# A change to a kernel

A Trainium2 kernel in Tile for eight cores. Each change is traced through the code before it is run; then its result is given, and at the end why.

## The inputs

From the reference program:

~~~python
D_MODEL = 1024
BATCH = 1
SEQ = 2048
DEPTH = 1
S5_WIDTH = D_MODEL
S5_GROUP = 16
S5_GROUPS = S5_WIDTH // S5_GROUP
S5_STATE = 64
SSD_HEAD_DIM = 64
SSD_WIDTH = D_MODEL
SSD_HEADS = SSD_WIDTH // SSD_HEAD_DIM
SSD_GROUPS = 2
SSD_STATE = 128
SSD_CONV = 4
SSD_CHUNK = 128
SSD_CONV_DIM = SSD_WIDTH + 2 * SSD_GROUPS * SSD_STATE
MIX_WIDTH = S5_WIDTH + SSD_WIDTH
IN_PROJ = S5_WIDTH + SSD_WIDTH + SSD_CONV_DIM + SSD_HEADS
IN_SPLITS = (S5_WIDTH, S5_WIDTH + SSD_WIDTH, S5_WIDTH + SSD_WIDTH + SSD_CONV_DIM)
FFN_HIDDEN = ((8 * D_MODEL + 3 * 256 - 1) // (3 * 256)) * 256
EPS = 1e-6
kernel_name = 'hybrid_s5_ssd_parallel_heads'
_first_inputs = setup_float32
_narrow_inputs = setup_float32
~~~

The reference program's inputs, by name, type and shape, before any split over the cores:

~~~text
x: bfloat16 [1, 2048, 1024]
norm_mix: bfloat16 [1, 1024]
w_in: bfloat16 [1, 1024, 3600]
s5_lam_re: bfloat16 [1, 64, 64]
s5_lam_im: bfloat16 [1, 64, 64]
s5_log_step: bfloat16 [1, 64]
s5_b_re: bfloat16 [1, 64, 64, 16]
s5_b_im: bfloat16 [1, 64, 64, 16]
s5_c_re: bfloat16 [1, 64, 16, 64]
s5_c_im: bfloat16 [1, 64, 16, 64]
s5_d: bfloat16 [1, 1024]
s5_w_glu: bfloat16 [1, 1024, 1024]
s5_b_glu: bfloat16 [1, 1024]
s5_norm: bfloat16 [1, 1024]
ssd_conv_w: bfloat16 [1, 4, 1536]
ssd_conv_b: bfloat16 [1, 1536]
ssd_dt_bias: bfloat16 [1, 16]
ssd_a_log: bfloat16 [1, 16]
ssd_d: bfloat16 [1, 16]
ssd_norm: bfloat16 [1, 1024]
w_out: bfloat16 [1, 2048, 1024]
norm_ffn: bfloat16 [1, 1024]
w_gate: bfloat16 [1, 1024, 2816]
w_up: bfloat16 [1, 1024, 2816]
w_down: bfloat16 [1, 2816, 1024]
norm_final: bfloat16 [1024]
~~~

## The kernel

This version passes the check below.

~~~python
import math
import numpy as np
import concourse.bass as bass
from concourse import mybir
from concourse.kernels.custom_comms.mesh import (
    tile_mesh_allgather_device,
    tile_mesh_alltoall_device,
)
ACT = mybir.ActivationFunctionType
ALU = mybir.AluOpType
F32 = mybir.dt.float32
BF = mybir.dt.bfloat16
ALL = ("core_a", "core_b", "hbm")
GROUPS = [list(range(8))]
EPS = 1e-6
TWO_PI = 2.0 * math.pi
C1 = 6.28125
C2 = TWO_PI - C1
MAGIC = 12582912.0
PI_F = 3.1415925
TURN = 6.283185
NB4 = 17
def input_shard_spec():
    g = (None, ALL, None)
    return {
        "s5_lam_re": g,
        "s5_lam_im": g,
        "s5_log_step": (None, ALL),
        "s5_b_re": (None, ALL, None, None),
        "s5_b_im": (None, ALL, None, None),
        "s5_c_re": (None, ALL, None, None),
        "s5_c_im": (None, ALL, None, None),
        "s5_d": (None, ALL),
    }
def kernel(tc, ins, outs):
    nc = tc.nc
    import ml_dtypes
    out = outs[0]
    V, S, G, T = nc.vector, nc.scalar, nc.gpsimd, nc.tensor
    ar = np.arange(128)
    ident_np = np.eye(128, dtype=np.float32)
    u_np = (ar[:, None] <= ar[None, :]).astype(np.float32)
    sl_np = (ar[:, None] > ar[None, :]).astype(np.float32)
    cbf = nc.inline_tensor(
        np.concatenate([ident_np, u_np, sl_np, np.ones((128, 128), np.float32)], axis=1).astype(ml_dtypes.bfloat16),
        name="const_bf",
    )
    kv = np.zeros((128, 17 + 16 + 128 + 66 + 66), np.float32)
    kv[:, 0:17] = np.arange(17)
    kv[:, 17:33] = 15 - np.arange(16)
    kv[:, 33:161] = np.arange(128)
    top = ar < 64
    o = 161
    for a, b, steps in ((0.25, 0.5, kv[0, 0:17]), (0.5, 0.75, kv[0, 0:17]), (0.25, 0.0, kv[0, 17:33]), (0.5, 0.25, kv[0, 17:33])):
        n = len(steps)
        kv[:, o : o + n] = steps
        kv[:, o + 66 : o + 66 + n] = np.where(top, a, b)[:, None]
        o += n
    cf = nc.inline_tensor(np.concatenate([kv, u_np, np.ones((128, 128), np.float32), sl_np], axis=1), name="const_f")
    NKV = kv.shape[1]
    pt = np.zeros((8, 16), np.float32)
    for r in range(8):
        pt[r, 0:8] = np.arange(8) < r
        pt[r, 8] = r > 0
    ptab = nc.inline_tensor(pt, name="pid_tab")
    pools = []
    order = tc.manual_schedule(engines={mybir.EngineType.PE, mybir.EngineType.Activation, mybir.EngineType.DVE, mybir.EngineType.Pool, mybir.EngineType.SP})
    order.__enter__()
    def sb(name, bufs=1):
        p = tc.sbuf_pool(name=name, bufs=bufs)
        pools.append(p)
        return p.__enter__()
    cst = sb("cst")
    wp = sb("wp", 6)
    act = sb("act")
    prm = sb("prm")
    ps = tc.psum_pool(name="ps", bufs=5)
    psp = ps.__enter__()
    pt_ = tc.psum_pool(name="pst", bufs=2)
    ptp = pt_.__enter__()
    pa_ = tc.psum_pool(name="psa", bufs=1)
    pap = pa_.__enter__()
    def mm():
        return psp.tile([128, 512], F32, name="mm")
    def tp():
        return ptp.tile([128, 1024], BF, name="tp")
    def b4(name, shape=(128, 2, 1024), dt=BF):
        return act.tile(list(shape), dt, name=name, tag="b4", bufs=NB4)
    def c2(name, shape=(128, 1024), dt=BF):
        return act.tile(list(shape), dt, name=name, tag="c2", bufs=5)
    def k1(name):
        return act.tile([128, 256], F32, name=name, tag="k1", bufs=5)
    def take(gen, n):
        for _ in range(n):
            if next(gen, gen) is gen:
                return
    def drain(gen):
        for _ in gen:
            pass
    nhalf = cst.tile([128, 4], F32, name="nhalf")
    G.memset(nhalf[:], -0.5)
    ss = act.tile([128, 3], F32, name="ss")
    G.memset(ss[:], 0.0)
    warm = act.tile([128, 1], F32, name="warm")
    V.memset(warm[:], 0.0)
    hp = prm.tile([128, 1], F32, name="hp")
    V.memset(hp[:], math.pi / 2)
    S.activation(warm[:], warm[:], ACT.Exp)
    wz = act.tile([128, 512], BF, name="wz")
    V.memset(wz[:], 0.0)
    pz_ = mm()
    for _ in range(18):
        T.matmul(pz_[:], wz[:, 0:128], wz[:], start=True, stop=True)
    W3 = b4("W3", (128, 8, 256))
    V.memset(W3[:], 0.0)
    pid = nc.sync.partition_id()
    x = ins["x"]
    xr = cst.tile([128, 2, 1024], BF, name="xr")
    for t in range(2):
        nc.sync.dma_start(out=xr[:, t, :], in_=x[0, bass.ds(pid * 256 + t * 128, 128), :])
    xh = c2("xh", (3, 1024))
    nc.sync.dma_start(out=xh[:], in_=x[0, bass.ds((pid * 256 + 2045) % 2048, 3), :])
    ptb = cst.tile([128, 16], F32, name="ptb")
    nc.sync.dma_start(out=ptb[:], in_=ptab[bass.ds(pid, 1), :].to_broadcast([128, 16]))
    cb = cst.tile([128, 512], BF, name="cb")
    nc.scalar.dma_start(out=cb[:], in_=cbf[:, :])
    ident, umask, slow, ones = cb[:, 0:128], cb[:, 128:256], cb[:, 256:384], cb[:, 384:512]
    off = {"norm_mix": 0, "s5_lam_re": 8, "s5_lam_im": 16, "ssd_conv_w": 24, "ssd_conv_b": 72}
    offB = {"s5_norm": 0, "ssd_norm": 8, "norm_ffn": 16, "s5_b_glu": 24}
    vecA = act.tile([84, 128], BF, name="vecA")
    vecB = act.tile([32, 128], BF, name="vecB")
    def rows(ap):
        return ap.rearrange("(r c) -> r c", c=128)
    nc.scalar.dma_start(out=vecA[0:8, :], in_=rows(ins["norm_mix"][0]))
    for nm in ("s5_lam_re", "s5_lam_im"):
        o = off[nm]
        nc.scalar.dma_start(out=vecA[o : o + 8, :].rearrange("r (d n) -> r d n", d=2), in_=ins[nm][0].unsqueeze(1).to_broadcast([8, 2, 64]))
    stb = prm.tile([128, 8], BF, name="stb")
    nc.gpsimd.dma_start(out=stb[:], in_=ins["s5_log_step"][:, :].to_broadcast([128, 8]))
    nc.gpsimd.dma_start(out=vecA[72:84, :], in_=rows(ins["ssd_conv_b"][0]))
    nc.gpsimd.dma_start(out=vecA[24:72, :], in_=rows(ins["ssd_conv_w"][0].rearrange("k c -> (k c)")))
    cfb = cst.tile([128, NKV + 384], F32, name="cfb")
    nc.gpsimd.dma_start(out=cfb[:], in_=cf[:, :])
    uf, onesf, slf = (cfb[:, NKV + 128 * i : NKV + 128 * i + 128] for i in range(3))
    win = ins["w_in"][0].rearrange("(k p) n -> p k n", p=128)
    wdt = cst.tile([128, 8, 16], BF, name="wdt")
    nc.gpsimd.dma_start(out=wdt[:], in_=win[:, :, 3584:3600])
    rowb = cst.tile([1, 1568], BF, name="rowb")
    nc.gpsimd.dma_start(out=rowb[:, 1536:1552], in_=ins["ssd_dt_bias"][:, :])
    hb = cst.tile([128, 32], BF, name="hb")
    nc.gpsimd.dma_start(out=hb[:, 0:16], in_=ins["ssd_a_log"][:, :].to_broadcast([128, 16]))
    def wtile(src, cols):
        t = wp.tile([128, 8, 512], BF, name="w")
        nc.sync.dma_start(out=t[:, :, 0:cols], in_=src)
        return t
    w_u = [wtile(win[:, :, i * 512 : (i + 1) * 512], 512) for i in range(2)]
    Bp = prm.tile([128, 2, 8, 16], BF, name="Bp")
    for i, nm in enumerate(("s5_b_re", "s5_b_im")):
        for d in range(2):
            nc.sync.dma_start(out=Bp[d * 64 : d * 64 + 64, i], in_=ins[nm][0].rearrange("g p h -> p g h"))
    Cn = prm.tile([128, 2, 128], BF, name="Cn")
    for i, nm in enumerate(("s5_c_re", "s5_c_im")):
        nc.sync.dma_start(out=Cn[:, i, :].rearrange("r (d n) -> r d n", d=2), in_=ins[nm][0].rearrange("g h p -> (g h) p").unsqueeze(1).to_broadcast([128, 2, 64]))
    w_x = [None] * 3
    for i in (2, 0):
        w_x[i] = wtile(win[:, :, 2048 + i * 512 : 2048 + (i + 1) * 512], 512)
    dsk = prm.tile([16, 128], BF, name="dsk")
    nc.sync.dma_start(out=dsk[:], in_=ins["s5_d"][:, :].to_broadcast([16, 128]))
    nc.sync.dma_start(out=rowb[:, 0:1536], in_=ins["ssd_conv_b"][:, :])
    nc.sync.dma_start(out=hb[:, 16:32], in_=ins["ssd_d"][:, :].to_broadcast([128, 16]))
    gates = prm.tile([1, 8, 8], BF, name="gates")
    def gate(i, src):
        nc.sync.dma_start(out=gates[:, i, :], in_=src)
    junk = act.tile([128, 1024], BF, name="junk")
    junk2 = c2("junk2")
    S.activation(junk[:], xr[:, 0, :], ACT.Square, accum_out=ss[:, 0:1])
    V.scalar_tensor_tensor(junk2[:], xr[:, 1, :], 1.0, xr[:, 1, :], ALU.mult, ALU.mult, accum_out=ss[:, 1:2])
    rs = act.tile([128, 3], F32, name="rs")
    pv = tp()
    T.transpose(pv[:, 0:84], vecA[:], ident[0:84, 0:84])
    vt = cst.tile([128, 84], F32, name="vt")
    V.tensor_scalar(rs[:, 0:2], ss[:, 0:2], 1.0 / 1024, EPS, ALU.mult, ALU.add)
    G.tensor_tensor(rs[:, 0:2], rs[:, 0:2], nhalf[:, 0:2], ALU.pow)
    V.tensor_copy(out=vt[:], in_=pv[:, 0:84])
    S.activation(junk[0:3, :], xh[:], ACT.Square, accum_out=ss[0:3, 2:3])
    V.tensor_scalar(rs[0:3, 2:3], ss[0:3, 2:3], 1.0 / 1024, EPS, ALU.mult, ALU.add)
    G.tensor_tensor(rs[0:3, 2:3], rs[0:3, 2:3], nhalf[0:3, 0:1], ALU.pow)
    vt2 = cst.tile([128, 32], F32, name="vt2")
    def vcol(nm, i):
        return vt[:, off[nm] + i : off[nm] + i + 1] if nm in off else vt2[:, offB[nm] + i : offB[nm] + i + 1]
    xn = b4("xn")
    xhn = c2("xhn", (3, 1024))
    for t in range(2):
        V.tensor_scalar(xn[:, t, :], xr[:, t, :], rs[:, t : t + 1], None, ALU.mult)
    xnT = b4("xnT", (128, 8, 260))
    N = {}
    step = prm.tile([128, 8], F32, name="step")
    S.activation(step[:], stb[:], ACT.Exp)
    sph = c2("sph")
    cph = c2("cph")
    def s5_params():
        lr = vt[:, 8:16]
        li = vt[:, 16:24]
        e1 = prm.tile([128, 8], F32, name="e1")
        ang = prm.tile([128, 8], F32, name="ang")
        V.tensor_mul(ang[:], li, step[:])
        V.tensor_mul(e1[:], lr, step[:])
        mag = prm.tile([128, 8, 33], F32, name="mag")
        kvec = cfb[:, 0:33].unsqueeze(1).to_broadcast([128, 8, 33])
        V.tensor_tensor(mag[:], e1[:].unsqueeze(2).to_broadcast([128, 8, 33]), kvec, ALU.mult)
        yield
        S.activation(mag[:], mag[:], ACT.Exp)
        sm = prm.tile([128, 8], F32, name="sm")
        th = prm.tile([128, 8], F32, name="th")
        V.tensor_scalar(sm[:], ang[:], 1.0 / TWO_PI, MAGIC, ALU.mult, ALU.add)
        V.tensor_scalar(sm[:], sm[:], MAGIC, None, ALU.subtract)
        V.scalar_tensor_tensor(th[:], sm[:], -C1, ang[:], ALU.mult, ALU.add)
        yield
        V.scalar_tensor_tensor(th[:], sm[:], -C2, th[:], ALU.mult, ALU.add)
        V.tensor_scalar(th[:], th[:], PI_F, -PI_F, ALU.min, ALU.max)
        tht = prm.tile([128, 8], F32, name="tht")
        V.tensor_scalar(tht[:], th[:], 1.0 / TWO_PI, None, ALU.mult)
        args = prm.tile([128, 8, 66], F32, name="args")
        G.tensor_tensor(args[:], tht[:].unsqueeze(2).to_broadcast([128, 8, 66]), cfb[:, 161:227].unsqueeze(1).to_broadcast([128, 8, 66]), ALU.mult)
        G.tensor_tensor(args[:], args[:], cfb[:, 227:293].unsqueeze(1).to_broadcast([128, 8, 66]), ALU.add)
        yield
        t16 = prm.tile([128, 8], F32, name="t16")
        V.tensor_scalar(t16[:], tht[:], 16.0, None, ALU.mult)
        V.tensor_scalar(sm[:], t16[:], MAGIC, MAGIC, ALU.add, ALU.subtract)
        V.tensor_tensor(t16[:], t16[:], sm[:], ALU.subtract)
        phi = b4("phi", (128, 8, 128), F32)
        prn = b4("prn", (128, 1024), F32)
        pf = phi[:].rearrange("p g c -> p (g c)")
        G.tensor_tensor(phi[:], t16[:].unsqueeze(2).to_broadcast([128, 8, 128]), cfb[:, 33:161].unsqueeze(1).to_broadcast([128, 8, 128]), ALU.mult)
        yield
        af = args[:].rearrange("p a b -> p (a b)")
        rnd = b4("rnd", (128, 528), F32)
        V.tensor_scalar(rnd[:], af, MAGIC, MAGIC, ALU.add, ALU.subtract)
        V.tensor_tensor(af, af, rnd[:], ALU.subtract)
        sc = prm.tile([128, 16, 8], F32, name="sc")
        sn, cs, nr, q0 = (sc[:, i, :] for i in range(4))
        S.activation(warm[:], warm[:], ACT.Silu)
        S.activation(sn, th[:], ACT.Sin)
        S.activation(q0, th[:], ACT.Abs)
        S.activation(cs, q0, ACT.Sin, bias=hp[:], scale=-1.0)
        S.activation(af, af, ACT.Sin, scale=TURN)
        lam = vt[:, 8:24].rearrange("p (a g) -> p a g", a=2)
        den2, den, ee, pr, cc = (sc[:, 4:6, :], sc[:, 6, :], sc[:, 7:10, :], sc[:, 10:14, :], sc[:, 14:16, :])
        V.tensor_mul(den2, lam, lam)
        V.tensor_add(den, den2[:, 0], den2[:, 1])
        V.reciprocal(den, den)
        V.tensor_scalar(prn[:], pf, MAGIC, MAGIC, ALU.add, ALU.subtract)
        G.tensor_tensor(pf, pf, prn[:], ALU.subtract)
        yield
        m1 = mag[:, :, 1]
        V.tensor_tensor(nr, cs, m1, ALU.mult)
        V.tensor_tensor(ee[:, 1], sn, m1, ALU.mult)
        V.tensor_scalar(ee[:, 0:3:2], nr.unsqueeze(1).to_broadcast([128, 2, 8]), 1.0, None, ALU.subtract)
        V.tensor_tensor(pr[:, 0:2], ee[:, 0:2], lam, ALU.mult)
        V.tensor_tensor(pr[:, 2:4], ee[:, 1:3], lam, ALU.mult)
        V.tensor_tensor(cc[:, 0], pr[:, 0], pr[:, 1], ALU.add)
        V.tensor_tensor(cc[:, 1], pr[:, 2], pr[:, 3], ALU.subtract)
        V.tensor_tensor(cc, cc, den.unsqueeze(1).to_broadcast([128, 2, 8]), ALU.mult)
        yield
        S.activation(sph[:], pf, ACT.Sin, scale=TURN)
        S.activation(pf, pf, ACT.Abs)
        S.activation(cph[:], pf, ACT.Sin, bias=hp[:], scale=-TURN)
        yield
        PQ1 = args[:, :, 34:66]
        V.tensor_tensor(PQ1.rearrange("p g (a k) -> p g a k", a=2), PQ1.rearrange("p g (a k) -> p g a k", a=2), mag[:, :, 17:33].unsqueeze(2).to_broadcast([128, 8, 2, 16]), ALU.mult)
        H = prm.tile([128, 2, 8, 16], BF, name="H")
        hq = b4("hq", (128, 2, 8, 32), F32)
        for i in range(2):
            V.tensor_tensor(hq[:, i], PQ1, cc[:, i].unsqueeze(2).to_broadcast([128, 8, 32]), ALU.mult)
        V.tensor_tensor(H[:, 0], hq[:, 0, :, 0:16], hq[:, 1, :, 16:32], ALU.add)
        V.tensor_tensor(H[:, 1], hq[:, 0, :, 16:32], hq[:, 1, :, 0:16], ALU.subtract)
        yield
        PQ = prm.tile([128, 8, 34], BF, name="PQ")
        V.tensor_tensor(PQ[:].rearrange("p g (a k) -> p g a k", a=2), args[:, :, 0:34].rearrange("p g (a k) -> p g a k", a=2), mag[:, :, 0:17].unsqueeze(2).to_broadcast([128, 8, 2, 17]), ALU.mult)
        def cmul(dst, Xe, Ye, A, B, n, op, engs):
            t = b4("cm", (128, 8, n, 16))
            sh = [128, 8, n, 16]
            engs[0].tensor_tensor(dst[:], Xe.unsqueeze(3).to_broadcast(sh), A.unsqueeze(2).to_broadcast(sh), ALU.mult)
            engs[1].tensor_tensor(t[:], Ye.unsqueeze(3).to_broadcast(sh), B.unsqueeze(2).to_broadcast(sh), ALU.mult)
            yield
            V.tensor_tensor(dst[:], dst[:], t[:], op)
            yield
        W1t = N["W1t"] = b4("W1t", (128, 8, 16, 16))
        W2a = N["W2a"] = b4("W2a", (128, 8, 17, 16))
        W2b = N["W2b"] = b4("W2b", (128, 8, 16, 16))
        m16 = N["m16"] = b4("m16", (128, 8, 128), F32)
        Pe, Qe = PQ[:, :, 0:17], PQ[:, :, 17:34]
        N["w2a"] = cmul(W2a, Pe, Qe, Cp[:, 0], Cp[:, 1], 17, ALU.add, (G, G))
        N["w2b"] = cmul(W2b, Qe[:, :, 1:17], Pe[:, :, 1:17], Cp[:, 0], Cp[:, 1], 16, ALU.subtract, (G, V))
        yield from cmul(W1t, H[:, 0], H[:, 1], Bp[:, 0], Bp[:, 1], 16, ALU.add, (V, G))
        S.copy(m16[:], mag[:, :, 16:17].to_broadcast([128, 8, 128]))
        V.memset(m16[:, :, 0:1], 0.0)
        yield
    sp = s5_params()
    take(sp, 1)
    V.tensor_scalar(xhn[:], xh[:], rs[0:3, 2:3], ptb[0:3, 8:9], ALU.mult, ALU.mult)
    diag = act.tile([128, 12, 4, 128], BF, name="diag", tag="s16", bufs=2)
    wcv = vt[:, 24:72].rearrange("p (k j) -> p j k", j=12)
    def tap(j):
        G.tensor_tensor(diag[:, j], ident.unsqueeze(1).to_broadcast([128, 4, 128]), wcv[:, j].unsqueeze(2).to_broadcast([128, 4, 128]), ALU.mult)
    uT = b4("uT", (128, 8, 256))
    pu = [mm() for _ in range(4)]
    def u_first(ks):
        for k in ks:
            for j in range(4):
                T.matmul(pu[j][:, 0:256], w_u[0][:, k, j * 128 : (j + 1) * 128], xnT[:, k, 4:260], start=k == 0, stop=k == 7)
    for k2 in range(4):
        p = tp()
        for kk in range(2):
            for t in range(2):
                k = k2 * 2 + kk
                T.transpose(p[:, kk * 512 + t * 128 : kk * 512 + 128 + t * 128], xn[:, t, k * 128 : (k + 1) * 128], ident)
        S.activation(xnT[:, 2 * k2, 4:260], p[:, 0:256], ACT.Copy, scale=vcol("norm_mix", 2 * k2))
        V.tensor_scalar(xnT[:, 2 * k2 + 1, 4:260], p[:, 512:768], vcol("norm_mix", 2 * k2 + 1), None, ALU.mult)
        if k2:
            u_first((2 * k2 - 2, 2 * k2 - 1))
        take(sp, 1)
    u_first((6, 7))
    for j in (8, 9, 10):
        tap(j)
    def uevac(j, p):
        if j % 2:
            V.tensor_copy(out=uT[:, j, :], in_=p[:, 0:256])
        else:
            S.copy(uT[:, j, :], p[:, 0:256])
    for j in range(4):
        uevac(j, pu[j])
    take(sp, 1)
    for j in range(4, 8):
        p = mm()
        for k in range(8):
            T.matmul(p[:, 0:256], w_u[1][:, k, (j - 4) * 128 : (j - 3) * 128], xnT[:, k, 4:260], start=k == 0, stop=k == 7)
        uevac(j, p)
    uAll = b4("uAll", (128, 8, 256))
    tile_mesh_alltoall_device(tc, uAll[:], uT[:], replica_groups=GROUPS, stream="u")
    gate(0, uAll[0:1, 7, 0:8])
    w_x[1] = wtile(win[:, :, 2048 + 512 : 2048 + 1024], 512)
    w_z = [wtile(win[:, :, 1024 + i * 512 : 1024 + (i + 1) * 512], 512) for i in range(2)]
    for nm, o in offB.items():
        nc.sync.dma_start(out=vecB[o : o + 8, :], in_=rows(ins[nm][0]))
    gfin = cst.tile([128, 1024], BF, name="gfin")
    nc.sync.dma_start(out=gfin[:], in_=ins["norm_final"][:].unsqueeze(0).to_broadcast([128, 1024]))
    wglu = ins["s5_w_glu"][0].rearrange("(k p) n -> p k n", p=128)
    wout = ins["w_out"][0].rearrange("(k p) n -> p k n", p=128)
    w_g = [wtile(wglu[:, :, i * 512 : (i + 1) * 512], 512) for i in range(2)]
    w_ob = [wtile(wout[:, 8:16, i * 512 : (i + 1) * 512], 512) for i in range(2)]
    dtp = act.tile([128, 2, 16], F32, name="dtp")
    dta = act.tile([128, 3, 16], F32, name="dta")
    dtb = act.tile([128, 2, 16], BF, name="dtb")
    dhi = act.tile([128, 2, 16], BF, name="dhi")
    edec = act.tile([128, 112], F32, name="edec")
    wx = act.tile([128, 3, 16], BF, name="wx")
    et0 = act.tile([128, 16], BF, name="et0")
    U16 = mybir.dt.uint16
    PAY = 144
    snd = c2("snd", (128, 8, PAY), U16)
    rcv = c2("rcv", (128, 8, PAY), U16)
    seg = [b4("seg", (128, 16, 128)) for _ in range(2)]
    def decays():
        S.activation(dtp[:].rearrange("p a b -> p (a b)"), pd[:, 0:32], ACT.Softplus)
        ahb = act.tile([128, 16], F32, name="ahb")
        S.activation(ahb[:], hb[:, 0:16], ACT.Exp)
        yield
        for t in range(2):
            V.scalar_tensor_tensor(dta[:, t, :], dtp[:, t, :], -1.0, ahb[:], ALU.mult, ALU.mult)
        V.tensor_copy(out=dhi[:], in_=dta[:, 0:2, :])
        V.tensor_copy(out=dta[:, 2, :], in_=dta[:, 0, :])
        V.tensor_copy(out=dtb[:], in_=dtp[:])
        for c in range(2):
            V.tensor_tensor(seg[c][:], umask.unsqueeze(1).to_broadcast([128, 16, 128]), dhi[:, c, :].unsqueeze(2).to_broadcast([128, 16, 128]), ALU.mult)
        yield
        pc = pap.tile([128, 512], F32, name="acc")
        df = dta[:].rearrange("p a b -> p (a b)")
        T.matmul(pc[:, 0:32], uf, df[:, 0:32], start=True, stop=True, skip_group_check=True)
        T.matmul(pc[:, 64:112], slf, df, start=True, stop=False, skip_group_check=True)
        T.matmul(pc[:, 64:80], onesf, df[:, 16:32], start=False, stop=True, skip_group_check=True)
        T.matmul(pc[:, 32:64], onesf, df[:, 0:32], start=True, stop=True, skip_group_check=True)
        S.activation(edec[:], pc[:, 0:112], ACT.Exp)
        V.tensor_mul(edec[:, 48:64], edec[:, 48:64], edec[:, 32:48])
        V.tensor_mul(wx[:, 0:2, :].rearrange("p a b -> p (a b)"), edec[:, 64:96], dtp[:].rearrange("p a b -> p (a b)"))
        V.tensor_mul(wx[:, 2, :], edec[:, 96:112], dtp[:, 0, :])
        V.tensor_copy(out=et0[:], in_=edec[:, 32:48])
        V.tensor_copy(
            out=snd[:, :, 128:PAY].bitcast(F32).rearrange("p (g s) h -> p g s h", g=2),
            in_=edec[:, 48:64].rearrange("p (g h) -> p g h", g=2).unsqueeze(2).to_broadcast([128, 2, 4, 8]),
        )
        yield
    L = [b4("L", (128, 16, 128)) for _ in range(2)]
    def seg_exp():
        for c in range(2):
            for q in range(4):
                p = mm()
                T.matmul(p[:], slow, seg[c][:, q * 4 : q * 4 + 4, :].rearrange("p a b -> p (a b)"), start=True, stop=True)
                S.activation(L[c][:, q * 4 : q * 4 + 4, :].rearrange("p a b -> p (a b)"), p[:], ACT.Exp)
                if q % 2:
                    yield
    p = tp()
    for k in range(8):
        T.transpose(p[:, k * 4 : k * 4 + 3], xhn[:, k * 128 : (k + 1) * 128], ident[0:3, 0:3])
    V.tensor_tensor(xnT[:, :, 1:4], p[:, 0:32].rearrange("p (k c) -> p k c", c=4)[:, :, 0:3], vt[:, 0:8].unsqueeze(2).to_broadcast([128, 8, 3]), ALU.mult)
    take(sp, 2)
    pd = pap.tile([128, 512], F32, name="acc")
    for t in range(2):
        T.matmul(pd[:, t * 16 : t * 16 + 16], ones[0:1, :], rowb[:, 1536:1552], start=t == 0, stop=False, skip_group_check=True)
        for k in range(8):
            T.matmul(pd[:, t * 16 : t * 16 + 16], xnT[:, k, 4 + t * 128 : 132 + t * 128], wdt[:, k, :], start=False, stop=k == 7, skip_group_check=True)
    dc = decays()
    xbc = act.tile([128, 12, 260], BF, name="xbc", tag="b6", bufs=1)
    uc = b4("uc", (128, 8, 16, 16))
    uv = uAll[:].rearrange("p r (c s) -> p s (r c)", s=16)
    U = b4("U", (128, 2, 8, 128))
    def s5_in():
        for q in range(2):
            p = tp()
            for s in range(8):
                T.transpose(p[:, s * 128 : s * 128 + 128], uv[:, q * 8 + s, :], ident)
            V.tensor_copy(out=uc[:, :, q * 8 : q * 8 + 8, :].rearrange("p g s h -> p s g h"), in_=p[:].rearrange("p (s g h) -> p s g h", s=8, g=8))
            yield
        for hf in range(2):
            p = tp()
            for g in range(8):
                T.transpose(p[:, g * 128 : g * 128 + 128], uc[:, g, hf * 8 : hf * 8 + 8, :].rearrange("p s h -> p (s h)"), ident)
            S.copy(U[:, hf].rearrange("p g c -> p (g c)"), p[:])
            yield
    Cp = prm.tile([128, 2, 8, 16], BF, name="Cp")
    W1a = b4("W1a", (128, 2, 8, 128))
    W1b = b4("W1b", (128, 2, 8, 128))
    def w1_t():
        W1t = N["W1t"]
        for hf in range(2):
            p = tp()
            for g in range(8):
                T.transpose(p[:, g * 128 : g * 128 + 128], W1t[:, g, hf * 8 : hf * 8 + 8, :].rearrange("p s h -> p (s h)"), ident)
            pv2 = p[:].rearrange("p (g r) -> p g r", r=128)
            S.copy(W1a[:, hf], pv2)
            V.tensor_copy(out=W1b[:, hf, :, 0:64], in_=pv2[:, :, 64:128])
            S.mul(W1b[:, hf, :, 64:128], pv2[:, :, 0:64], -1.0)
            yield
    wt = w1_t()
    si = s5_in()
    sx = seg_exp()
    for n, j in enumerate((8, 9, 10, 11, 0, 1, 2, 3, 4, 5, 6, 7)):
        p = mm()
        for k in range(8):
            T.matmul(p[:, 0:259], w_x[j // 4][:, k, (j % 4) * 128 : (j % 4 + 1) * 128], xnT[:, k, 1:260], start=k == 0, stop=k == 7)
        if n == 0:
            p2 = tp()
            for i in range(2):
                T.transpose(p2[:, i * 128 : i * 128 + 128], Cn[:, i, :], ident)
            V.tensor_copy(out=Cp[:].rearrange("p a g h -> p (a g h)"), in_=p2[:, 0:256])
        (V.tensor_copy if n < 4 else S.copy)(out=xbc[:, j, 0:259], in_=p[:, 0:259])
        if n == 0:
            take(sp, 1)
            for t in (11, 0, 1, 2, 3, 4, 5, 6, 7):
                tap(t)
        if n in (0, 8):
            take(dc, 1)
        if n in (3, 4, 6, 7):
            take(si, 1)
        if n == 5:
            drain(sp)
            take(dc, 1)
        if n in (7, 8):
            take(wt, 1)
        if n > 8:
            take(sx, 1)
    drain(sx)
    W1t, W2a, W2b, m16 = (N[i] for i in ("W1t", "W2a", "W2b", "m16"))
    BC = c2("BC", (128, 4, 256))
    def conv_bc():
        for j in range(4):
            p = mm()
            for k in range(4):
                T.matmul(p[:, 0:256], diag[:, 8 + j, k, :], xbc[:, 8 + j, k : k + 256], start=k == 0, stop=k == 3)
            S.activation(BC[:, j, :], p[:, 0:256], ACT.Silu, bias=vcol("ssd_conv_b", 8 + j))
            yield
    wst = b4("wst", (128, 1024), F32)
    tmp = b4("tmp", (128, 1024), F32)
    pcs = b4("pcs", (128, 2, 8, 128))
    G.memset(pcs[:, :, :, 0:1], 0.0)
    def s5_states(q):
        cols = slice(q * 512, q * 512 + 512)
        pa, pb = mm(), mm()
        for w, pp in ((W1a, pa), (W1b, pb)):
            for g4 in range(4):
                g = q * 4 + g4
                for hf in range(2):
                    T.matmul(pp[:, g4 * 128 : g4 * 128 + 128], w[:, hf, g, :], U[:, hf, g, :], start=hf == 0, stop=hf == 1, skip_group_check=True)
        V.tensor_tensor(wst[:, cols], pa[:], cph[:, cols], ALU.mult)
        V.tensor_tensor(tmp[:, cols], pb[:], sph[:, cols], ALU.mult)
        V.tensor_tensor(wst[:, cols], wst[:, cols], tmp[:, cols], ALU.add)
        V.tensor_tensor_scan(wst[:, cols], m16[:].rearrange("p g c -> p (g c)")[:, cols], wst[:, cols], 0.0, ALU.mult, ALU.add)
    def s5_rotate(q):
        cols = slice(q * 512, q * 512 + 512)
        w3 = wst[:, cols].rearrange("p (g c) -> p g c", c=128)
        for i, tb in enumerate((cph, sph)):
            V.tensor_tensor(pcs[:, i, q * 4 : q * 4 + 4, 1:128], w3[:, :, 0:127], tb[:, cols].rearrange("p (g c) -> p g c", c=128)[:, :, 0:127], ALU.mult)
    def hsplit(ap):
        return ap.rearrange("q (h p) -> q p h", p=64)
    def hv(ap):
        return ap.rearrange("q (g p h) -> q g p h", g=2, h=8)
    def hbc(ap):
        return ap.rearrange("q (g h) -> q g h", g=2).unsqueeze(2).to_broadcast([128, 2, 64, 8])
    def ph(ap):
        return ap.rearrange("q (p h) -> q p h", h=8)
    xs = b4("xs")
    def conv_x():
        for c in range(2):
            for h in range(2):
                p = mm()
                T.matmul(p[:], ones[0:1, :], rowb[:, h * 512 : h * 512 + 512], start=True, stop=False, skip_group_check=True)
                for i in range(4):
                    for k in range(4):
                        T.matmul(
                            p[:, i * 128 : (i + 1) * 128],
                            xbc[:, h * 4 + i, c * 128 + k : c * 128 + k + 128],
                            diag[:, h * 4 + i, k, :],
                            start=False,
                            stop=(i == 3 and k == 3),
                            skip_group_check=True,
                        )
                S.activation(ph(xs[:, c, h * 512 : h * 512 + 512]), hsplit(p[:]), ACT.Silu)
                yield
    dskd = prm.tile([16, 8, 16], F32, name="dskd")
    V.tensor_tensor(dskd[:], dsk[:].rearrange("p (g h) -> p g h", h=16), ident[0:16, 0:16].unsqueeze(1).to_broadcast([16, 8, 16]), ALU.mult)
    Kt = b4("Kt", (16, 8, 256))
    zs = b4("zs")
    def zproj():
        for t in range(2):
            for h in range(2):
                p = mm()
                for k in range(8):
                    T.matmul(p[:], xnT[:, k, 4 + t * 128 : 132 + t * 128], w_z[h][:, k, :], start=k == 0, stop=k == 7)
                S.activation(zs[:, t, h * 512 : h * 512 + 512], p[:], ACT.Silu)
                yield
    zp = zproj()
    CBm = act.tile([128, 4, 128], BF, name="CBm")
    t1 = b4("t1")
    def cb_masked():
        for c in range(2):
            p = mm()
            for g in range(2):
                T.matmul(p[:, g * 128 : g * 128 + 128], BC[:, g, c * 128 : c * 128 + 128], BC[:, 2 + g, c * 128 : c * 128 + 128], start=True, stop=True, skip_group_check=True)
            V.tensor_tensor(CBm[:, c * 2 : c * 2 + 2, :], p[:, 0:256].rearrange("p (g l) -> p g l", g=2), umask.unsqueeze(1).to_broadcast([128, 2, 128]), ALU.mult)
        for c in range(2):
            for q in range(4):
                lq = L[c][:, q * 4 : q * 4 + 4, :]
                V.tensor_tensor(lq, lq, CBm[:, c * 2 + q // 2, :].unsqueeze(1).to_broadcast([128, 4, 128]), ALU.mult)
    def ssd_in():
        for c in range(2):
            for g in range(2):
                p = mm()
                for h in range(8):
                    T.matmul(p[:, h * 64 : h * 64 + 64], L[c][:, g * 8 + h, :], ph(xdt[:, c, g * 512 : g * 512 + 512])[:, :, h], start=True, stop=True, skip_group_check=True)
                V.tensor_tensor(hsplit(t1[:, c, g * 512 : g * 512 + 512]), hsplit(p[:]), ph(xsD[:, c, g * 512 : g * 512 + 512]), ALU.add)
            yield
    cx, cbc, w2a, w2b, zp, sd = conv_x(), conv_bc(), N["w2a"], N["w2b"], zproj(), ssd_in()
    take(w2a, 1)
    take(w2b, 1)
    drain(cbc)
    drain(w2a)
    for gp in range(4):
        p = mm()
        for g2 in range(2):
            g = gp * 2 + g2
            T.matmul(p[0:16, g2 * 256 : g2 * 256 + 256], W1t[:, g, 15, :], W2a[:, g, 0:16, :].rearrange("p t h -> p (t h)"), start=True, stop=True, skip_group_check=True)
        pk = p[0:16, :].rearrange("p (g k) -> p g k", k=256)
        gs2 = slice(gp * 2, gp * 2 + 2)
        V.tensor_tensor(Kt[:, gs2, 0:16], pk[:, :, 0:16], dskd[:, gs2, :], ALU.add)
        S.copy(out=Kt[:, gs2, 16:256], in_=pk[:, :, 16:256])
    for s in range(8):
        nc.sync.dma_start(out=W3[s * 16 : s * 16 + 16, :, s * 16 : 256], in_=Kt[:, :, 0 : 256 - 16 * s])
    s5_states(0)
    take(cx, 2)
    s5_states(1)
    take(cx, 2)
    Brm = act.tile([128, 2, 256], BF, name="Brm")
    p = tp()
    for c in range(2):
        for g in range(2):
            T.transpose(p[:, (c * 2 + g) * 128 : (c * 2 + g + 1) * 128], BC[:, g, c * 128 : c * 128 + 128], ident)
    S.copy(Brm[:].rearrange("p a b -> p (a b)"), p[:, 0:512])
    xw = act.tile([128, 3, 1024], BF, name="xw", tag="b6", bufs=1)
    for i, c in enumerate((0, 1)):
        V.tensor_tensor(hv(xw[:, i, :]), hv(xs[:, c, :]), hbc(wx[:, i, :]), ALU.mult)
    xsD = b4("xsD")
    for c in range(2):
        G.tensor_tensor(hv(xsD[:, c, :]), hv(xs[:, c, :]), hbc(hb[:, 16:32]), ALU.mult)
    for g in range(2):
        p = mm()
        for c in range(2):
            T.matmul(p[:], Brm[:, c, g * 128 : g * 128 + 128], xw[:, c, g * 512 : g * 512 + 512], start=c == 0, stop=c == 1)
        S.copy(snd[:, g * 4 : g * 4 + 4, 0:128].bitcast(BF), p[:].rearrange("p (s f) -> p s f", s=4))
    tile_mesh_alltoall_device(tc, rcv[:], snd[:], replica_groups=GROUPS, stream="s")
    G.tensor_tensor(hv(xw[:, 2, :]), hv(xs[:, 0, :]), hbc(wx[:, 2, :]), ALU.mult)
    take(zp, 2)
    drain(w2b)
    for q in range(2):
        s5_rotate(q)
    pvo = b4("pvo", (128, 8, 128))
    G.memset(pvo[:, 0, :], 0.0)
    G.tensor_copy(out=pvo[:, 1, :], in_=rcv[:, 0, 0:128].bitcast(BF))
    ef = b4("ef", (128, 7, 128), F32)
    for r in range(1, 7):
        e_in = ef[:, r - 1, :] if r > 1 else rcv[:, 0, 0:128].bitcast(BF)
        e_out = ef[:, r, :]
        G.tensor_tensor(e_out.rearrange("q (p h) -> q p h", h=8), e_in.rearrange("q (p h) -> q p h", h=8), rcv[:, r, 128:PAY].bitcast(F32).unsqueeze(1).to_broadcast([128, 16, 8]), ALU.mult)
        G.tensor_tensor(e_out, e_out, rcv[:, r, 0:128].bitcast(BF), ALU.add)
    G.tensor_copy(out=pvo[:, 2:8, :], in_=ef[:, 1:7, :])
    prev = b4("prev")
    tile_mesh_alltoall_device(tc, prev[:, 0, :].rearrange("p (s f) -> p s f", s=8), pvo[:], replica_groups=GROUPS, stream="s")
    gate(1, prev[0:1, 0, 0:8])
    w_oa = [wtile(wout[:, 0:8, i * 512 : (i + 1) * 512], 512) for i in range(2)]
    gs = b4("gs", (128, 16, 8, 16))
    gT = b4("gT", (128, 128, 16))
    gA = b4("gA", (128, 8, 256))
    for gp in range(4):
        p = mm()
        for g2 in range(2):
            g = gp * 2 + g2
            o = p[:, g2 * 256 : g2 * 256 + 256]
            T.matmul(o, pcs[:, 0, g, :], W2a[:, g, 1:17, :].rearrange("p t h -> p (t h)"), start=True, stop=False, skip_group_check=True)
            T.matmul(o, pcs[:, 1, g, :], W2b[:, g].rearrange("p t h -> p (t h)"), start=False, stop=False, skip_group_check=True)
            T.matmul(o, U[:, 0, g, :], W3[:, g, :], start=False, stop=False, skip_group_check=True)
            T.matmul(o[:, 128:256], U[:, 1, g, :], W3[:, g, 0:128], start=False, stop=True, skip_group_check=True)
        S.activation(
            gs[:, :, gp * 2 : gp * 2 + 2, :].rearrange("p t g h -> p g t h"),
            p[:].rearrange("p (g t h) -> p g t h", g=2, t=16),
            ACT.Gelu_apprx_tanh,
        )
    cb_masked()
    xdt = b4("xdt")
    for c in range(2):
        V.tensor_tensor(hv(xdt[:, c, :]), hv(xs[:, c, :]), hbc(dtb[:, c, :]), ALU.mult)
    for q in range(2):
        p = tp()
        for t in range(8):
            T.transpose(p[:, t * 128 : t * 128 + 128], gs[:, q * 8 + t].rearrange("p g h -> p (g h)"), ident)
        S.copy(out=gT[:, :, q * 8 : q * 8 + 8].rearrange("p c t -> p t c"), in_=p[:].rearrange("p (t c) -> p t c", t=8))
    tile_mesh_alltoall_device(tc, gA[:], gT[:].rearrange("p (s c) t -> p s (c t)", s=8), replica_groups=GROUPS, stream="g")
    drain(zp)
    pv = tp()
    T.transpose(pv[:, 0:32], vecB[:], ident[0:32, 0:32])
    V.tensor_copy(out=vt2[:], in_=pv[:, 0:32])
    hbg = act.tile([128, 8], F32, name="hbg")
    V.tensor_scalar(hbg[:], vt2[:, 24:32], 0.5, None, ALU.mult)
    S0 = c2("S0")
    for g in range(2):
        p = mm()
        T.matmul(p[:], Brm[:, 0, g * 128 : g * 128 + 128], xw[:, 2, g * 512 : g * 512 + 512], start=True, stop=True)
        S.copy(S0[:, g * 512 : g * 512 + 512], p[:])
    drain(sd)
    yb = b4("yb")
    sy = act.tile([128, 2], F32, name="sy")
    def yoff(c):
        for g in range(2):
            cs_ = slice(g * 512, g * 512 + 512)
            p = mm()
            T.matmul(p[:], BC[:, 2 + g, c * 128 : c * 128 + 128], prev[:, c, cs_], start=True, stop=True)
            ev = edec[:, c * 16 + g * 8 : c * 16 + g * 8 + 8].unsqueeze(1).to_broadcast([128, 64, 8])
            V.tensor_tensor(hsplit(yb[:, c, cs_]), ph(p[:]), ev, ALU.mult)
        V.tensor_tensor(yb[:, c, :], yb[:, c, :], t1[:, c, :], ALU.add)
        (V if c else G).tensor_tensor(yb[:, c, :], yb[:, c, :], zs[:, c, :], ALU.mult)
    V.tensor_tensor(hv(prev[:, 1, :]), hv(prev[:, 0, :]), hbc(et0[:]), ALU.mult)
    V.tensor_tensor(prev[:, 1, :], prev[:, 1, :], S0[:], ALU.add)
    yoff(0)
    yoff(1)
    ya = b4("ya", (128, 8, 256))
    sg = b4("sg", (128, 8, 256))
    sq = b4("sq", (128, 8, 256))
    def glu(n):
        p = mm()
        for k in range(8):
            T.matmul(p[:, 0:256], w_g[n // 4][:, k, (n % 4) * 128 : (n % 4 + 1) * 128], gA[:, k, :], start=k == 0, stop=k == 7)
        S.activation(sg[:, n, :], p[:, 0:256], ACT.Tanh, bias=hbg[:, n : n + 1], scale=0.5)
        yield
        V.scalar_tensor_tensor(sg[:, n, :], sg[:, n, :], 1.0, gA[:, n, :], ALU.add, ALU.mult)
        V.tensor_scalar(ya[:, n, :], sg[:, n, :], vcol("s5_norm", n), None, ALU.mult)
        G.tensor_tensor(sq[:, n, :], sg[:, n, :], sg[:, n, :], ALU.mult)
        yield
    gl = [glu(n) for n in range(8)]
    for n in range(4):
        take(gl[n], 1)
    for c in range(2):
        S.activation(junk[:], yb[:, c, :], ACT.Square, accum_out=sy[:, c : c + 1])
    for n in range(4, 8):
        take(gl[n], 1)
    take(gl[0], 1)
    take(gl[1], 1)
    V.tensor_scalar(sy[:], sy[:], 1.0 / 1024, EPS, ALU.mult, ALU.add)
    G.tensor_tensor(sy[:], sy[:], nhalf[:, 0:2], ALU.pow)
    take(gl[2], 1)
    take(gl[3], 1)
    for c in range(2):
        V.tensor_scalar(yb[:, c, :], yb[:, c, :], sy[:, c : c + 1], None, ALU.mult)
    ybT = b4("ybT", (128, 8, 256))
    for k2 in range(4):
        p = tp()
        for kk in range(2):
            k = k2 * 2 + kk
            for c in range(2):
                T.transpose(p[:, kk * 256 + c * 128 : kk * 256 + c * 128 + 128], yb[:, c, k * 128 : k * 128 + 128], ident)
        S.activation(ybT[:, 2 * k2, :], p[:, 0:256], ACT.Copy, scale=vcol("ssd_norm", 2 * k2))
        V.tensor_scalar(ybT[:, 2 * k2 + 1, :], p[:, 256:512], vcol("ssd_norm", 2 * k2 + 1), None, ALU.mult)
    for n in range(4, 8):
        take(gl[n], 1)
    eps = act.tile([128, 2], F32, name="eps")
    V.memset(eps[:, 0:1], EPS)
    V.memset(eps[:, 1:2], 4.0 * EPS)
    def rstd_of(src, dst, e):
        pz = pap.tile([128, 512], F32, name="acc")
        for k in range(8):
            if k == 7:
                yield
            T.matmul(pz[:, 0:256], ones, src[:, k, :], start=k == 0, stop=k == 7)
        S.activation(dst, pz[:, 0:256], ACT.Abs_reciprocal_sqrt, bias=eps[:, e : e + 1], scale=1.0 / 1024)
    xa = b4("xa", (128, 8, 256))
    def out_ssd(n):
        wc = slice((n % 4) * 128, (n % 4 + 1) * 128)
        p = mm()
        for t in range(2):
            T.matmul(p[:, t * 128 : t * 128 + 128], xr[:, t, n * 128 : n * 128 + 128], ident, start=t == 0, stop=False, skip_group_check=True)
        for k in range(8):
            T.matmul(p[:, 0:256], w_ob[n // 4][:, k, wc], ybT[:, k, :], start=False, stop=k == 7, skip_group_check=True)
        if n % 2:
            S.copy(xa[:, n, :], p[:, 0:256])
        else:
            V.tensor_copy(out=xa[:, n, :], in_=p[:, 0:256])
    for n in range(8):
        out_ssd(n)
        if n == 5:
            S.activation(warm[:], warm[:], ACT.Abs_reciprocal_sqrt, bias=eps[:, 0:1])
    ra = k1("ra")
    drain(rstd_of(sq, ra[:], 1))
    x1 = b4("x1", (128, 8, 256))
    sq2 = b4("sq2", (128, 8, 256))
    hU = b4("hU", (128, 8, 256))
    hT = b4("hT", (128, 8, 256))
    for n in range(8):
        wc = slice((n % 4) * 128, (n % 4 + 1) * 128)
        p = mm()
        for k in range(8):
            T.matmul(p[:, 0:256], w_oa[n // 4][:, k, wc], ya[:, k, :], start=k == 0, stop=k == 7)
        t_ = k1("xt")
        V.tensor_tensor(t_[:], p[:, 0:256], ra[:], ALU.mult)
        V.tensor_tensor(x1[:, n, :], t_[:], xa[:, n, :], ALU.add)
        V.tensor_scalar(hU[:, n, :], x1[:, n, :], vcol("norm_ffn", n), None, ALU.mult)
        S.activation(sq2[:, n, :], x1[:, n, :], ACT.Square)
    rf = k1("rf")
    rn = rstd_of(sq2, rf[:], 0)
    take(rn, 1)
    RAW = 3
    wgate = ins["w_gate"][0].rearrange("(k p) n -> p k n", p=128)
    wup = ins["w_up"][0].rearrange("(k p) n -> p k n", p=128)
    wdown = ins["w_down"][0].rearrange("(k p) n -> p k n", p=128)
    ff = act.tile([128, 22, 256], BF, name="ff", tag="s16", bufs=2)
    wd = []
    def load_down():
        a = len(wd)
        if a < 11:
            t = b4("wd")
            nc.sync.dma_start(out=t[:], in_=wdown[:, a * 2 : a * 2 + 2, :])
            wd.append(t)
    for b in range(6):
        n4 = 4 if b < 5 else 2
        wg = wtile(wgate[:, :, b * 512 : b * 512 + n4 * 128], n4 * 128)
        wu = wtile(wup[:, :, b * 512 : b * 512 + n4 * 128], n4 * 128)
        if b >= 2:
            load_down()
            load_down()
            load_down()
        for i in range(n4):
            j = b * 4 + i
            h_ = hU if j < RAW else hT
            p, p2 = mm(), mm()
            for k in range(8):
                T.matmul(p[:, 0:256], wg[:, k, i * 128 : i * 128 + 128], h_[:, k, :], start=k == 0, stop=k == 7)
            if j == 0:
                drain(rn)
            for k in range(8):
                T.matmul(p2[:, 0:256], wu[:, k, i * 128 : i * 128 + 128], h_[:, k, :], start=k == 0, stop=k == 7)
            gt = act.tile([128, 256], BF, name="gt", bufs=3)
            if j < RAW:
                gf = k1("gf")
                V.tensor_tensor(gf[:], p[:, 0:256], rf[:], ALU.mult)
                S.activation(gt[:], gf[:], ACT.Silu)
                gu = k1("gu")
                V.tensor_tensor(gu[:], p2[:, 0:256], rf[:], ALU.mult)
                V.tensor_tensor(ff[:, j, :], gu[:], gt[:], ALU.mult)
                if j < 2:
                    for n in range(4 * j, 4 * j + 4):
                        V.tensor_tensor(hT[:, n, :], hU[:, n, :], rf[:], ALU.mult)
            else:
                S.activation(gt[:], p[:, 0:256], ACT.Silu)
                V.tensor_tensor(ff[:, j, :], p2[:, 0:256], gt[:], ALU.mult)
    fin = b4("fin")
    S.activation(warm[:], warm[:], ACT.Abs_reciprocal_sqrt, bias=eps[:, 0:1])
    sf = act.tile([128, 2], F32, name="sf")
    sfh = act.tile([128, 2, 2], F32, name="sfh")
    for t in range(2):
        pp = [mm(), mm()]
        for h in range(2):
            for i in range(4):
                T.matmul(pp[h][:, i * 128 : i * 128 + 128], x1[:, h * 4 + i, t * 128 : t * 128 + 128], ident, start=i == 0, stop=False, skip_group_check=True)
            for j in range(22):
                T.matmul(pp[h][:], ff[:, j, t * 128 : t * 128 + 128], wd[j // 2][:, j % 2, h * 512 : h * 512 + 512], start=False, stop=j == 21, skip_group_check=True)
            S.activation(junk[:, 0:512], pp[h][:], ACT.Square, accum_out=sfh[:, t, h : h + 1])
            if h == 0:
                V.tensor_scalar(sfh[:, t, 0:1], sfh[:, t, 0:1], 1.0 / 1024, EPS, ALU.mult, ALU.add)
        S.activation(sf[:, t : t + 1], sfh[:, t, 1:2], ACT.Abs_reciprocal_sqrt, bias=sfh[:, t, 0:1], scale=1.0 / 1024)
        for h in range(2):
            hs = slice(h * 512, h * 512 + 512)
            V.scalar_tensor_tensor(fin[:, t, hs], pp[h][:], sf[:, t : t + 1], gfin[:, hs], ALU.mult, ALU.mult)
        ev_ = act.tile([128, 8, 1024], BF, name="every", tag="s16", bufs=2)
        tile_mesh_allgather_device(tc, ev_[:], fin[:, t, :], "R P F -> S P R F", replica_groups=GROUPS)
        nc.sync.dma_start(out=out[0].rearrange("(r t p) d -> t p r d", r=8, t=2)[t], in_=ev_[:])
    order.__exit__(None, None, None)
    pa_.__exit__(None, None, None)
    pt_.__exit__(None, None, None)
    ps.__exit__(None, None, None)
    for p in reversed(pools):
        p.__exit__(None, None, None)
~~~

## The check

Each version is built for the chip and then run in the instruction-level simulator with its race detector on. The run must end, and the outputs must be finite and agree with the reference within bounds. A version can fail by a data race, a semaphore race, a deadlock, NaN or inf, wrong values, a read of memory that it has not written, or a refusal by the build. The simulator fills memory that was never written with NaN and refuses most reads of bytes that still belong to an earlier tile. Tile gives a tile its slot at its first write; tiles of one tag take their slots in the order in which the code first writes them, while other ready work may be reordered; a deadlock over slots is found when the kernel is built.

## Change 1, to the kernel above

~~~diff
--- before.py
+++ after.py
@@ -2,6 +2,8 @@
 import numpy as np
 import concourse.bass as bass
 from concourse import mybir
+from concourse.libnrt import PhysicalAddress, get_dma_mask_from_physical, logical_to_physical_core_id
+from concourse.kernels.custom_comms.operand import DstId, remote_transfer
 from concourse.kernels.custom_comms.mesh import (
     tile_mesh_allgather_device,
     tile_mesh_alltoall_device,
@@ -799,6 +801,32 @@
                 S.activation(gt[:], p[:, 0:256], ACT.Silu)
                 V.tensor_tensor(ff[:, j, :], p2[:, 0:256], gt[:], ALU.mult)
     fin = b4("fin")
+    ev = [[wp.tile([128, 4, 1024], BF, name="w") for _ in range(2)] for _ in range(2)]
+    def collect(t, src, ev):
+        with tc.collective(replica_groups=GROUPS, shared_outs=[e[:] for e in ev], sems=1, stream=("out", t)) as cc:
+            (recv,) = cc.sems
+            for arm in tc.SwitchCoreId([mybir.EngineType.Pool, mybir.EngineType.SP], n=256):
+                first = arm.logical - arm.logical % 8
+                phys = [logical_to_physical_core_id(first + r, arm.node_id_4, trn_type="TRN2") for r in range(8)]
+                masks = [get_dma_mask_from_physical(p, phys[0]) for p in phys]
+                me = arm.logical % 8
+                to = PhysicalAddress.from_phys(phys[0])
+                cc.remote_dma_fused(
+                    [
+                        remote_transfer(
+                            dst_ids=[DstId(rid=to.rid, pnc=to.pnc)],
+                            dma_engine_mask=masks[me],
+                            remote_sem=recv.sem,
+                            src=src,
+                            dst=ev[me // 4][:, me % 4, :],
+                        )
+                    ]
+                )
+                if me == 0:
+                    cc.wait_inc(recv, sum(bin(m).count("1") for m in masks), acquire=[e[:] for e in ev])
+                    o = out[0].rearrange("(r t p) d -> t p r d", r=8, t=2)[t]
+                    for q in range(2):
+                        nc.sync.dma_start(out=o[:, q * 4 : q * 4 + 4, :], in_=ev[q][:])
     S.activation(warm[:], warm[:], ACT.Abs_reciprocal_sqrt, bias=eps[:, 0:1])
     sf = act.tile([128, 2], F32, name="sf")
     sfh = act.tile([128, 2, 2], F32, name="sfh")
@@ -816,9 +844,7 @@
         for h in range(2):
             hs = slice(h * 512, h * 512 + 512)
             V.scalar_tensor_tensor(fin[:, t, hs], pp[h][:], sf[:, t : t + 1], gfin[:, hs], ALU.mult, ALU.mult)
-        ev_ = act.tile([128, 8, 1024], BF, name="every", tag="s16", bufs=2)
-        tile_mesh_allgather_device(tc, ev_[:], fin[:, t, :], "R P F -> S P R F", replica_groups=GROUPS)
-        nc.sync.dma_start(out=out[0].rearrange("(r t p) d -> t p r d", r=8, t=2)[t], in_=ev_[:])
+        collect(t, fin[:, t, :], ev[t])
     order.__exit__(None, None, None)
     pa_.__exit__(None, None, None)
     pt_.__exit__(None, None, None)
~~~

### Trace

1. The diff, hunk by hunk.
   - Imports: `PhysicalAddress`, `get_dma_mask_from_physical`, `logical_to_physical_core_id`, `DstId`, `remote_transfer`.
   - After `fin`: `ev`, four tiles `[128, 4, 1024]` BF, pool `wp`, name "w", `bufs` 6. A helper `collect(t, src, ev)` opens a collective with one semaphore and stream `("out", t)`, sends one remote transfer per core, and on `me == 0` waits and stores two DMAs to `out`.
   - In the `t` loop: the `every` tile (tag "s16"), the mesh all-gather and the store of `ev_` go; `collect(t, fin[:, t, :], ev[t])` comes. No PSUM bank changes.

2. Slots of `wp`. A weight tile is `[128, 8, 512]` BF: 8 × 512 × 2 = 8192 bytes per partition. An `ev` tile is 4 × 1024 × 2 = 8192 bytes. The tag is the name "w" for both, so the six slots keep their size and SBUF does not grow.

3. Does the slot order close a cycle? The FFN loop writes `wg`, `wu` for b = 0 to 5, twelve tiles. The last six, of b = 3, 4, 5, fill the six slots. `ev[0][0]` and `ev[0][1]` are first used in the collective of t = 0, and take the slots of b = 3's pair. `ev[1]`'s two take those of b = 4. Their readers are the gate and up matmuls, which feed `ff`; every matmul into `pp` reads `ff`, and `fin` follows `pp`. Those readers therefore precede the send locally and wait on nothing in `collect`. All four `tile()` calls stand before the loop, but a slot is given only at first use. No cycle.

4. Can a peer's data land on core 0 while core 0 still multiplies b = 3's weights? A peer may reach t = 0 first, and its transfer writes core 0's `ev[0][me // 4]`. The lines hand those tiles over as `shared_outs=[e[:] for e in ev]` in `tc.collective`, which declares them as written by the group. Peers wait for a collective's ready signals, so a send waits for the receiver's slot. All eight cores open the same collective with the same tiles, so the slot choice is the same program everywhere. The internals of the ready exchange are left out of the printed code.

5. Indices of the transfer. me = 0: `ev[0][:, 0, :]`. me = 3: `ev[0][:, 3, :]`. me = 4: `ev[1][:, 0, :]`. me = 7: `ev[1][:, 3, :]`. Inside `collect`, `ev` is the parameter `ev[t]`, so t = 1 uses the other pair. Source `fin[:, t, :]` is `[128, 1024]` BF, and the destination slice is `[128, 1024]` BF. The eight destinations are disjoint, and together cover both tiles, so the stores read no unwritten byte.

6. The semaphore. Each sender uses `dma_engine_mask=masks[me]`, where `masks[r]` is computed from `phys[r]` to `phys[0]`. The wait is for `sum(bin(m).count("1") for m in masks)`, the total of engine bits over the eight senders, self included. The Trainium skill's DMA page states that each participating engine's last descriptor posts a strongly ordered +1 after that engine's data. If each mask held k engines, the eight senders would give 8k and the wait 8k, so it ends only when all bytes of all senders have landed. Could t = 1's increments meet t = 0's wait? A fast peer could send t = 1 before a slow peer's t = 0 data has landed. Each call opens its own collective with `sems=1` and its own stream, `("out", 0)` and `("out", 1)`, so each count has its own semaphore while both are in flight. No other line increments `recv`.

7. The wait on other cores. Cores 1 to 7 have no `wait_inc`, and no peer sends to them. Their `recv` is never raised, so nothing is left to clear there. On core 0 the wait consumes the full count.

8. Order of the stores. `acquire=[e[:] for e in ev]` puts the arrival of both tiles before their readers; the two `nc.sync.dma_start` read `ev[q][:]` afterwards, inside the same arm. SP and Pool are the engines named in `tc.SwitchCoreId`, and the store is on SP, so it belongs to an engine that branches. No compute instruction stands in an arm.

9. Store shapes. `out[0]` is `[2048, 1024]`; `"(r t p) d -> t p r d"` with r = 8, t = 2 gives p = 128, and `[t]` is `[128, 8, 1024]`. q = 0 takes ranks 0 to 3, q = 1 ranks 4 to 7, each `[128, 4, 1024]`, equal to `ev[q]`. Core r holds rows r × 256 + t × 128 + p, as in `x[0, bass.ds(pid * 256 + t * 128, 128), :]`. For r = 5, t = 1 the row start is 1408 on both sides. Values land where the previous store put them.

10. Lifetime of `fin[:, t, :]`. `fin` has its own "b4" tile, and t = 1 writes the other half, `fin[:, 1, hs]`. The pending send of t = 0 reads `fin[:, 0, :]`, which nothing rewrites. The "s16" tag loses the two `every` tiles; its remaining tiles, `diag` and `ff`, fit its two slots. The slot waits that left with the removed block were those of `every` on the earlier readers of "s16"; no new tile uses those slots.

11. Which cores hold the result? Before, every core received all ranks and stored all of `out`. Now the store stands under `me == 0`, so cores 1 to 7 store nothing to their `out`. Is that read by the check? The printed lines show no output specification; `input_shard_spec` names inputs only. If the result is taken from the first core, the output is complete: 2 × 2 stores × 128 × 4 × 1024 = 2,097,152 elements, the whole 2048 × 1024. If each core's copy were compared, seven would be unwritten and hold NaN. The comparing code is left out, so no printed line decides it.

12. Legality. The remote transfer is SBUF to SBUF, without cast or PSUM operand, and the stores are BF to `out` as before. The skill warns of transposing DMAs beside remote writes; all transposes here are `T.transpose` on the PE, so that hazard does not arise.

13. Weighing. Slots, counts, indices and lifetimes close. The riskiest new access is the peers' write into core 0's recycled "w" slots, closed by `shared_outs`, and then core 0's read, closed by `wait_inc` with `acquire`. What stays open is whether an `out` stored only on core 0 satisfies the check. With no printed line against it, the forecast is a pass with a moderate reserve; otherwise NaN in the other cores' copies would be met.

Verdict before the run: it passes the check (chance of passing: 64 in 100).

### Result

The version passed the check.

## Why change 1 passed

A near version read memory that it had not written, or went out of bounds:

~~~text
concourse.bass_interp.WorkerFailure: Worker process crashed during simulation: 4 (exit code 1), 5 (exit code 1), 7 (exit code 1)
Worker 4 raised RuntimeError: Attempt to read data for sbuf tensor w_2091 (id: 194) accessed memory that's potentially conflicting with
- w_1852 (line 155, id: 169)
(The other workers' errors are in this exception's `raised`, and on stderr.)
~~~

From that version to this one:

~~~diff
--- before.py
+++ after.py
@@ -806,5 +806,5 @@
         with tc.collective(replica_groups=GROUPS, shared_outs=[e[:] for e in ev], sems=1, stream=("out", t)) as cc:
             (recv,) = cc.sems
-            for arm in tc.SwitchCoreId([mybir.EngineType.Pool], n=256):
+            for arm in tc.SwitchCoreId([mybir.EngineType.Pool, mybir.EngineType.SP], n=256):
                 first = arm.logical - arm.logical % 8
                 phys = [logical_to_physical_core_id(first + r, arm.node_id_4, trn_type="TRN2") for r in range(8)]
@@ -825,7 +825,7 @@
                 if me == 0:
                     cc.wait_inc(recv, sum(bin(m).count("1") for m in masks), acquire=[e[:] for e in ev])
-        o = out[0].rearrange("(r t p) d -> t p r d", r=8, t=2)[t]
-        for q in range(2):
-            nc.sync.dma_start(out=o[:, q * 4 : q * 4 + 4, :], in_=ev[q][:])
+                    o = out[0].rearrange("(r t p) d -> t p r d", r=8, t=2)[t]
+                    for q in range(2):
+                        nc.sync.dma_start(out=o[:, q * 4 : q * 4 + 4, :], in_=ev[q][:])
     S.activation(warm[:], warm[:], ACT.Abs_reciprocal_sqrt, bias=eps[:, 0:1])
     sf = act.tile([128, 2], F32, name="sf")
~~~

The place closest to breaking is the read of `ev[q]` by the two `nc.sync.dma_start` stores. All eight transfers go to `phys[0]`, so only core 0's `ev` tiles are ever written; on cores 1 to 7 those "w" slots still hold a weight tile.

Here the stores stand under `if me == 0:`, after `cc.wait_inc(..., acquire=[e[:] for e in ev])`. By default that call executes nothing; the later reads of the `acquire` buffers on that core wait for the count. So core 0 reads after the announced count, and no other core reads at all. `SwitchCoreId` lists SP as well as Pool because the stores now sit in an arm.

The near version had the stores after the join, on every core. A read after the join waits for the largest total over the arms, and the join pads the other arms up to it. Cores 1 to 7 were therefore not held by any arrival and read slots that nobody had refilled. The message fits: on worker 4, a read of `w_2091` met bytes of `w_1852`. Workers 5 and 7 crashed too; their errors are not printed, likely the same. The rule comes from the message and the code: the simulator refuses most reads of bytes that still belong to an earlier tile.

On a chip. No chip run of this version is shown, and a pass in the simulator leaves that open.

The trace in hindsight. The forecast was right. Step 8 decided it: `acquire` covers the stores, which stand in the `me == 0` arm. Step 7 is false where it says "On core 0 the wait consumes the full count": `cc.wait_inc` by default executes nothing, and the two stores wait for the count instead. Step 6 treats the same call as a wait. Step 7 is also false in "Their `recv` is never raised": the join pads the arms without the call up to core 0's total. Step 3 is false where it says "every matmul into `pp` reads `ff`": the first four into each `pp[h]` read `x1` and `ident`; its conclusion holds, because the `ff` matmuls into the same tile also come before `fin`. The other numbers recount: 8192 bytes per tile, 25 "w" tiles before `ev` with the last six from b = 3 to 5, row 1408, 2,097,152 elements. The result settles step 11's doubt: storing `out` on core 0 alone satisfies the check. Steps 4 and 6 rested on the ready exchange and on the mask function, which are left out. No step asked what a store after the join would read on cores 1 to 7.

To carry over. When a gather to every core becomes a send to one core, check that each read of the receive buffer runs only on that core and after the announced count, for example inside the arm that announces the count, since an unguarded read after the join also runs on cores whose slot still holds an older tile.
